# A change to a kernel

A Trainium2 kernel in Tile. Each change is traced through the code before it is run; then its result is given, and at the end why.

## The inputs

From the reference program:

~~~python
D_MODEL = 1024
BATCH = 1
SEQ = 512
DEPTH = 1
DEC_BATCH = 8
DEC_SEQ = 1
PAST_LEN = 2048
PAGE_SIZE = 128
RET_DK = 256
RET_HEADS = D_MODEL // RET_DK
RET_DV = 2 * RET_DK
RET_QK = RET_HEADS * RET_DK
RET_V = RET_HEADS * RET_DV
RET_CHUNK = 128
ROPE_BASE = 10000.0
ATT_GROUPS = ((128, 1), (512, 4), (2048, 16))
N_GROUPS = len(ATT_GROUPS)
ATT_HPG = 4
ATT_HD = 128
ATT_HEADS = N_GROUPS * ATT_HPG
ATT_W = ATT_HEADS * ATT_HD
ATT_OUT = ATT_HPG * ATT_HD
ATT_STREAM_WIN = 128
FFN_HIDDEN = -(-8 * D_MODEL // (3 * 256)) * 256
EPS = 1e-6
IN_WIDTHS = (RET_QK, RET_QK, RET_V, RET_V, ATT_W, ATT_W, ATT_W, D_MODEL, D_MODEL)
IN_TOTAL = sum(IN_WIDTHS)
IN_SPLIT_IDX = tuple(int(c) for c in np.cumsum(IN_WIDTHS)[:-1])
kernel_name = "retnet_longnet_gated_hybrid"
_drawn_inputs = setup_inputs
def setup_inputs(seed: int = 0) -> dict:
    key = jax.random.key(seed)
    ks = jax.random.split(key, 16)
    nrm = jax.random.normal
    f32 = jnp.float32
    return {
        "x_prompt": nrm(ks[0], (BATCH, SEQ, D_MODEL), f32),
        "x_sample": nrm(ks[1], (DEC_BATCH, DEC_SEQ, D_MODEL), f32),
        "state_ret": 0.1 * nrm(ks[2], (DEPTH, DEC_BATCH, RET_HEADS, RET_DK, RET_DV), f32),
        "cache_kv_w128": nrm(ks[3], (DEPTH, DEC_BATCH, min(ATT_GROUPS[0][0], PAST_LEN), 2, ATT_HPG, ATT_HD), f32),
        "cache_kv_w512": nrm(ks[4], (DEPTH, DEC_BATCH, min(ATT_GROUPS[1][0], PAST_LEN), 2, ATT_HPG, ATT_HD), f32),
        "cache_kv_w2048": nrm(ks[5], (DEPTH, DEC_BATCH, min(ATT_GROUPS[2][0], PAST_LEN), 2, ATT_HPG, ATT_HD), f32),
        "ln1_g": 1.0 + 0.02 * nrm(ks[6], (DEPTH, D_MODEL), f32),
        "w_in": nrm(ks[7], (DEPTH, D_MODEL, IN_TOTAL), f32) * D_MODEL ** -0.5,
        "ret_gn_g": 1.0 + 0.02 * nrm(ks[8], (DEPTH, RET_V), f32),
        "w_pa": nrm(ks[9], (DEPTH, RET_V, D_MODEL), f32) * RET_V ** -0.5,
        "w_pb": nrm(ks[10], (DEPTH, ATT_OUT, D_MODEL), f32) * ATT_OUT ** -0.5,
        "w_o": nrm(ks[11], (DEPTH, D_MODEL, D_MODEL), f32) * D_MODEL ** -0.5,
        "ln2_g": 1.0 + 0.02 * nrm(ks[12], (DEPTH, D_MODEL), f32),
        "w_ffn_in": nrm(ks[13], (DEPTH, D_MODEL, 2 * FFN_HIDDEN), f32) * D_MODEL ** -0.5,
        "w_ffn_out": nrm(ks[14], (DEPTH, FFN_HIDDEN, D_MODEL), f32) * FFN_HIDDEN ** -0.5,
        "lnf_g": 1.0 + 0.02 * nrm(ks[15], (D_MODEL,), f32),
    }
def setup_inputs(seed=0):
    import zlib
    import numpy as np
    out = dict(_drawn_inputs(seed))
    spreads = {}
    factors = {'ret_gn_g': 8.0,
     'ln2_g': 4.059,
     'lnf_g': 8.016,
     'cache_kv_w128': 4.132,
     'cache_kv_w512': 4.227,
     'cache_kv_w2048': 4.32}
    for name, (base, spread) in spreads.items():
        noise = np.random.default_rng([zlib.crc32(name.encode()), seed]).standard_normal(out[name].shape)
        drawn = base * np.exp(spread * noise) if base else spread * noise
        out[name] = __import__('jax').numpy.asarray(drawn.astype(out[name].dtype))
    for name, factor in factors.items():
        out[name] = (out[name] * factor).astype(out[name].dtype)
    return out
~~~

## The kernel

This version passes the check below. Parts that the changes do not touch are left out, as marked.

~~~python
from collections import deque
from contextlib import ExitStack
import concourse.bass as bass
import concourse.tile as tile
from concourse import mybir
from concourse._compat import with_exitstack
F32 = mybir.dt.float32
F32R = mybir.dt.float32r
AF = mybir.ActivationFunctionType
ALU = mybir.AluOpType
AX = mybir.AxisListType
PSUM = bass.MemoryType.PSUM
DRAM = bass.MemoryType.DRAM
EPS = 1e-6
T, NS, C, D = 512, 8, 520, 1024
HF, HT = 260, 256
RH, DK, DV = 4, 256, 512
AH, HD = 4, 128
DILS = (1, 4, 16)
NFF = 22
NSUB = 194
CHUNKS = ((0, 8), (8, 8), (16, 6))
LAST = [(c, k) for k0 in (0, 4) for c in range(2) for k in range(k0, min(k0 + 4, 6))]
LAST[8:] = [(0, 4), (1, 4), (0, 5), (1, 5)]
INQ = (6, 7, 9, 10, 11, 13, 14, 15, 17, 18, 19, 21)
FFSEQ = []
for (a_, n_), ahead_ in zip(CHUNKS, (1, 1, 0)):
    FFSEQ += [("in", i_, i_ in INQ) for i_ in range(a_ and a_ + 1, a_ + n_ + ahead_)]
    FFSEQ += [("out", c_, True) for c_ in range(0, 8, 2) if ahead_]
QUADS = {128 + 2 * i_: 4 for i_, e_ in enumerate(FFSEQ) if e_[2]}
GAMMA = [1.0 - 2.0 ** (-5.0 - h) for h in range(RH)]
@with_exitstack
def tile_hybrid_layer(
    ctx: ExitStack,
# ... lines 35 to 37 left out
):
# ... lines 39 to 42 left out
    V, A, G_, PE, SP = nc.vector, nc.scalar, nc.gpsimd, nc.tensor, nc.sync
    cpool = ctx.enter_context(tc.tile_pool(name="cpool", bufs=1))
    wpool = ctx.enter_context(tc.tile_pool(name="wpool", bufs=3))
    bpool = ctx.enter_context(tc.tile_pool(name="bpool", bufs=1))
    dpool = ctx.enter_context(tc.tile_pool(name="dpool", bufs=1, space=DRAM))
    pmain = ctx.enter_context(tc.tile_pool(name="pmain", bufs=2, space=PSUM))
    pside = ctx.enter_context(tc.tile_pool(name="pside", bufs=3, space=PSUM))
    ctx.enter_context(tc.manual_schedule())
    def open_pool(name, side):
        return tc.alloc_tile_pool(name=name, bufs=1, side=side, reuse_waits="tile")
    def halves(ap):
        return ap.rearrange("p (f c) -> p f c", f=2)
    def tokv(ap):
        return halves(ap)[:, :, :HT]
    def smpv(ap):
        return halves(ap)[:, :, HT:HF]
    def tcol(t):
        return t + (4 if t >= HT else 0)
    def f32(ap):
        return ap.bitcast(F32)
    rp = open_pool("rp", "right")
    vec = cpool.tile([128, 40], F32, name="vec")
    warm = cpool.tile([128, 1], F32, name="warm")
# ... lines 66 to 68 left out
    om = rp.tile([128, NS, 32], F32, name="om")
    G_.memset(om, 0.0)
    G_.memset(om.rearrange("p b m -> p (b m)")[:, ::33], 1.0)
    xa = rp.tile([128, 4, C], F32, tag="g", name="xa")
    xb = [rp.tile([128, C], F32, tag="st", bufs=8, name=f"xb{i}") for i in range(4)]
    xraw = [xa[:, k, :] for k in range(4)] + xb
    cst = cpool.tile([128, 276], F32, name="cst")
# ... lines 76 to 80 left out
    g1v, g2v, gfv, gnv = vec[:, 0:8], vec[:, 8:16], vec[:, 16:24], vec[:, 24:40]
    tracks = {"P": deque(), "S": deque(), "Q": deque()}
    pattern = ["P"]
    tick = [0]
    delayed = []
    def later(n, fn):
        delayed.append([n, fn])
    def run_delayed(all_=False):
        for e in list(delayed):
            e[0] -= 1
            if all_ or e[0] <= 0:
                delayed.remove(e)
                e[1]()
    def step(name):
        q = tracks[name]
        while q:
            try:
                next(q[0])
                return
            except StopIteration:
                q.popleft()
    def pump():
        run_delayed()
        for name in pattern[tick[0] % len(pattern)]:
            step(name)
        tick[0] += 1
    def drain(name=None, all_=True):
        for nm in (name,) if name else ("P", "S", "Q"):
            while tracks[nm]:
                run_delayed()
                step(nm)
        if not name:
            run_delayed(True)
    def push(name, gen):
        tracks[name].append(gen)
        return gen
    def finish(name, gen):
        while gen in tracks[name]:
            run_delayed()
            step(name)
    raw, split, qsum = {}, {}, {}
# ... lines 122 to 131 left out
    NRAW = 4
    AHEAD = 5
    def load_sub(s):
        if s < NSUB:
            raw[s] = wpool.tile([128, 1024], F32, tag="raw", bufs=NRAW, name=f"raw{s}")
            SP.dma_start(raw[s], wall[s])
    def left(b):
        kind, s, j = blocks[b]
        if kind == "p":
            return raw[s][:, 512 * j:512 * j + 512]
        w = 128 * QUADS[s]
        t, i = ((s, 1), ("q", 0), (s + 1, 0), (s + 1, 1), ("q", 1), ("q", 0), (s, 0))[j]
        return (qsum[s] if t == "q" else raw[t])[:, i * w:(i + 1) * w]
    def block_sum(b):
# ... lines 146 to 149 left out
        if j == 1:
            qsum[s] = home[0].tile([128, 1024], F32, tag="qq", name=f"qq{s}")
# ... lines 152 to 158 left out
    def block_tiles(b):
        w = 128 * QUADS[blocks[b][1]] if blocks[b][0] == "q" else 512
        split[b] = tuple(wpool.tile([128, 512], F32R, tag=t, bufs=6, name=f"{t}{b}")[:, :w] for t in ("wh", "wl"))
        return split[b]
# ... lines 163 to 166 left out
        def low():
            V.tensor_tensor(l, r, f32(h), op=ALU.subtract)
            kind, s, j = blocks[b]
            if kind == "p" and j == 1:
                load_sub(s + NRAW)
            elif kind == "q" and j == 6:
                load_sub(s + NRAW)
                load_sub(s + 1 + NRAW)
        later(2, low)
    def advance(t):
        while done["add"] < min(t + AHEAD + 2, len(blocks)):
            b = done["add"]
            done["add"] += 1
            block_sum(b)
        while done["hi"] < min(t + AHEAD + 1, len(blocks)):
            b = done["hi"]
            done["hi"] += 1
            block_hi(b)
    tr = rp.tile([128, 2, C], F32, name="tr")
    for s in range(2):
        raw[s] = wpool.tile([128, 1024], F32, tag="raw", bufs=NRAW, name=f"raw{s}")
# ... lines 188 to 202 left out
    def product(pm, n, k, nk, src, fs):
        h, l = split[bid[n // 8, n % 8 // 4]]
        j = n % 4
        wh, wl = h[:, j * 128:(j + 1) * 128], l[:, j * 128:(j + 1) * 128]
        xh, xl = src(k)
        for w, x, first, last in ((wh, xh, k == 0, False), (wh, xl, False, False), (wl, xh, False, k == nk - 1)):
            for f in fs:
                PE.matmul(pm[:, f, :HF], w, x[f] if isinstance(x, tuple) else x[:, f * HF:(f + 1) * HF], start=first, stop=last)
    def begin(n):
        if n % 4 == 0:
            advance(bid[n // 8, n % 8 // 4])
    turn = {"next": 0, "busy": 1}
    def bank_pair(i):
        while True:
            t = pmain.tile([128, 2, 512], F32, tag="pm", name="pm")
            turn["next"] ^= 1
            if turn["next"] != i:
                return t
    def free_pair():
        turn["busy"] ^= 1
        return bank_pair(turn["busy"])
    def unit(nk, src, evac=None):
        pm = free_pair()
        for k in range(nk):
            n = pos[0]
            pos[0] += 1
            begin(n)
            product(pm, n, k, nk, src, (0, 1))
            pump()
        if evac:
            evac(pm[:, :, :HF])
        return pm[:, :, :HF]
    SEVEN = ((0, 0), (1, 3), (0, 4), (2, 1), (0, 5), (1, 2), (0, 6))
# ... lines 236 to 241 left out
        for _ in range(2):
# ... lines 243 to 262 left out
    def sbank(name="sp"):
        return pside.tile([128, 512], F32, tag="s", name=name)
    def abank(name="acc"):
        return pside.tile([128, 512], F32, tag="acc", bufs=1, name=name)
    def pe_T(out, in_, n=128):
        PE.transpose(out, in_, ident[:n, :n])
    BL = 65
    def rstd_rows(pool, ssq, rows, ncol, n, tag):
        v = pool.tile([128, 8], F32, tag=tag + "v", bufs=2, name="v")
        V.tensor_scalar(v[:rows, :ncol], ssq, 1.0 / n, EPS, op0=ALU.mult, op1=ALU.add)
        r = pool.tile([128, 8], F32, tag=tag + "r", bufs=2, name="r")
        G_.tensor_tensor(r[:rows, :ncol], v[:rows, :ncol], mhalf[:rows].to_broadcast([rows, ncol]), op=ALU.pow)
        return r
    def bcast_cols(out, r, rows, ncol):
        for j in range(ncol):
            PE.matmul(out[:, j, :], r[:rows, j:j + 1].to_broadcast([rows, 128]), ident[:rows, :rows],
                      start=True, stop=True)
    X0 = bpool.tile([128, 16, C], F32R, tag="bg", name="X0")
    X = bpool.tile([128, 16, C], F32R, tag="bx", name="X")
    def tmp(name="t"):
        return rp.tile([128, C], F32, tag="t", bufs=6, name=name)
# ... lines 284 to 287 left out
    def x0_split(k):
        A.activation(X0[:, k, :], xraw[k], AF.Copy, scale=g1v[:, k:k + 1])
        V.scalar_tensor_tensor(X0[:, 8 + k, :], xraw[k], g1v[:, k:k + 1], f32(X0[:, k, :]), op0=ALU.mult,
                               op1=ALU.subtract)
# ... lines 292 to 294 left out
    def w_split(s, i):
        (h, l), r = split[2 * s + i], left(2 * s + i)
        A.activation(h, r, AF.Copy)
        V.tensor_tensor(l, r, f32(h), op=ALU.subtract)
# ... lines 299 to 309 left out
    rs1 = rp.tile([128, C], F32, tag="rs", name="rs1")
    sqa = rp.tile([128, 2, C], F32, tag="kth", name="sqa")
# ... lines 312 to 317 left out
        for _ in range(13):
# ... lines 319 to 328 left out
        for _ in range(9):
# ... lines 330 to 335 left out
        for _ in range(6):
# ... lines 337 to 343 left out
    def norm_rot(tens, which):
        for t, rv in ((tens[which], tokv(rs1)), (tens[which + "s"], smpv(rs1))):
            for i in range(2):
                G_.tensor_tensor(halves(t[:, i, :]), halves(t[:, i, :]), rv, op=ALU.mult)
    def gen_xnorm():
        def parts(k, xn):
            A.activation(X[:, k, :], xn, AF.Copy)
            later(2, lambda: V.tensor_tensor(X[:, 8 + k, :], xn, f32(X[:, k, :]), op=ALU.subtract))
# ... lines 352 to 362 left out
    def x0src(k):
        return X0[:, k, :], X0[:, 8 + k, :]
    def xsrc(k):
        return X[:, k, :], X[:, 8 + k, :]
    SCO = (0, 512, 896, 1152)
    scs = [rp.tile([128, 1408], F32R, name=f"sc{i}") for i in range(2)]
    for i in range(2):
        G_.memset(f32(scs[i][:, 1152:1280]), 0.0)
    vd = [dpool.tile([8, DV], F32, name=f"vd{h}") for h in range(RH)]
    before = None
    for h in range(RH):
        Dt = rp.tile([128, T], F32, tag="Dt", bufs=1, name="Dt")
        A.dma_start(Dt, dmat[:, h, :])
        tens = {}
        def rot(which):
            st = {}
            cosv, sinv = halves(tr[:, 0, :]), halves(tr[:, 1, :])
            def ev0(pm):
                a, b = tmp("ra"), tmp("rb")
                V.tensor_tensor(halves(a), pm, cosv, op=ALU.mult)
                V.tensor_tensor(halves(b), pm, sinv, op=ALU.mult)
                st["a"], st["b"] = a, b
            def ev1(pm):
                a, b = st["a"], st["b"]
                full = rp.tile([128, 2, T], F32, tag=which + "T", name=which + "T")
                smp = rp.tile([128, 2, NS], F32, tag=which + "s", bufs=2, name=which + "s")
# ... lines 389 to 391 left out
                V.tensor_tensor(halves(d), pm, cosv, op=ALU.mult)
                for i, (u, w, op) in enumerate(((a, c, ALU.subtract), (b, d, ALU.add))):
                    V.tensor_tensor(halves(full[:, i, :]), tokv(u), tokv(w), op=op)
                    V.tensor_tensor(halves(smp[:, i, :]), smpv(u), smpv(w), op=op)
                if which == "k":
                    V.tensor_scalar(smp, smp, DK ** -0.5, None, op0=ALU.mult)
                tens[which], tens[which + "s"] = full, smp
            return ev0, ev1
        def gen_scores(h, tens, Dt):
            kt = [rp.tile([128, 4, DK], F32R, tag="kt" + i, name="kt" + i) for i in "hl"]
# ... lines 402 to 404 left out
            for x, i in ((q, "h"), (k, "l")):
                p = rp.tile([128, 4, T], F32R, tag="v" + i, bufs=1, name="p" + i)
                hi, lo = p[:, 0:2, :], p[:, 2:4, :]
                A.activation(hi, x, AF.Copy)
                later(3, lambda x=x, hi=hi, lo=lo: V.tensor_tensor(lo, x, f32(hi), op=ALU.subtract))
                parts.append((hi, lo))
                yield
            (qh, ql), (kh, kl) = parts
            for _ in range(3 if h else 8):
                yield
            for jb in range(4):
                n = T - 128 * jb
# ... lines 417 to 419 left out
                for i, (dt, x, y) in enumerate(mm):
                    PE.matmul(sp[:, :T - i0], x[:, dt, jb * 128:(jb + 1) * 128], y[:, dt, i0:], start=i == 0,
                              stop=i == len(mm) - 1)
                yield
                sp = sp[:, jb * 128 - i0:]
                t = tmp("sc")
                o = SCO[jb] + (128 if jb == 3 else 0)
                hi, lo = scs[0][:, o:o + n], scs[1][:, o:o + n]
                V.tensor_tensor(t[:, :n], sp[:, :n], Dt[:, :n], op=ALU.mult)
                A.activation(hi, t[:, :n], AF.Copy)
                later(2, lambda hi=hi, lo=lo, t=t, n=n: V.tensor_tensor(lo, t[:, :n], f32(hi), op=ALU.subtract))
            tens["v"] = [rp.tile([128, 4, DV], F32R, tag="v" + i, bufs=1, name="v" + i) for i in "hl"]
            for jp in range(2):
# ... lines 433 to 442 left out
                for i in range(2):
                    jb = 2 * jp + i
                    V.scalar_tensor_tensor(kt[1][:, jb, :], sp[:, i * 256:(i + 1) * 256], kdec[:, h, jb:jb + 1],
                                           f32(kt[0][:, jb, :]), op0=ALU.mult, op1=ALU.subtract)
        def gen_vT(h, c, vT, tens):
            yield
            sp = sbank()
            for jb in range(4):
                pe_T(sp[:, jb * 128:(jb + 1) * 128], vT[:, tcol(128 * jb):tcol(128 * jb) + 128])
            yield
            spv = sp.rearrange("p (j c) -> p j c", j=4)
            hi, lo = (v[:, :, c * 128:(c + 1) * 128] for v in tens["v"])
            A.activation(hi, spv, AF.Copy)
            yield
            V.tensor_tensor(lo, spv, f32(hi), op=ALU.subtract)
        def gen_out(h, tens):
            v, kt = tens["v"], tens["kt"]
            three = ((0, 0), (0, 1), (1, 0))
            acc = rp.tile([128, T], F32, tag="rs", name="ssa")
            for c in range(4):
                sp = sbank()
                for jb in range(4):
                    i0 = min(jb * 128, HT)
                    for x, y in three:
                        PE.matmul(sp[:, i0:], v[x][:, jb, c * 128:(c + 1) * 128], scs[y][:, SCO[jb]:SCO[jb] + T - i0],
                                  start=jb == 0 and x == y, stop=jb == 3 and x == 1)
                    if jb == 0:
                        yield
                yield
                if c == 0:
                    A.activation(acc, sp, AF.Square)
                else:
                    sq = tmp("sq")
                    A.activation(sq[:, :T], sp, AF.Square)
                    later(2, lambda sq=sq: G_.tensor_tensor(acc, acc, sq[:, :T], op=ALU.add))
                V.scalar_tensor_tensor(tokv(GT[:, 4 * h + c, :]), halves(sp), gnv[:, 4 * h + c:4 * h + c + 1],
                                       tokv(tens["g"][:, c, :]), op0=ALU.mult, op1=ALU.mult)
            tens["gdone"] = True
            for dt in range(2):
                sp = sbank()
                for jb in range(4):
                    for x, y in three:
                        PE.matmul(sp, kt[x][:, jb, dt * 128:(dt + 1) * 128], v[y][:, jb, :], start=jb == 0 and x == y,
                                  stop=jb == 3 and x == 1)
                    if jb % 2:
                        yield
                sf = tmp("sf")
                A.activation(sf[:, :DV], sp, AF.Copy)
                yield
                later(2, lambda sf=sf, dt=dt: SP.dma_start(s_p[0, 0, h, dt * 128:(dt + 1) * 128, :], sf[:, :DV]))
            sp = sbank()
            for j in range(4):
                PE.matmul(sp[:, j:j + 1], acc[:, j * 128:(j + 1) * 128], ones1, start=True, stop=True)
            yield
            r = rstd_rows(rp, sp[:, :4], 128, 4, DV, "gn")
            for _ in range(4):
                yield
            rs = sbank("rs")
            bcast_cols(rs.rearrange("p (j c) -> p j c", c=128), r[:, :4], 128, 4)
            yield
            for c in range(4):
                o = tokv(GT[:, 4 * h + c, :])
                V.tensor_tensor(o, o, halves(rs), op=ALU.mult)
                if c % 2:
                    yield
        def gen_sample(h, tens):
# ... lines 509 to 516 left out
            def load_state(i):
                if i < 2 * NS:
                    sts[i] = rp.tile([128, DV], F32, tag="st", bufs=8, name="st")
                    SP.dma_start(sts[i], state[0, i // 2, h, i % 2 * 128:i % 2 * 128 + 128, :])
            def load_v(b):
                if b < NS:
                    vbs[b] = rp.tile([128, DV], F32, tag="vb", bufs=2, name="vb")
                    SP.dma_start(vbs[b], vd[h][b:b + 1, :].to_broadcast([128, DV]))
            kvs = {}
            def outer(i):
                if i < 2 * NS:
                    b, dt = divmod(i, 2)
                    kvs[i] = tmp("kv")
                    A.activation(kvs[i][:, :DV], vbs[b], AF.Copy, scale=ks[:, dt, b:b + 1])
            ys = {}
            def store(i):
                SP.dma_start(s_s[0, i // 2, h, i % 2 * 128:i % 2 * 128 + 128, :], sts[i])
                later(6, lambda: load_state(i + 8))
            def first(i):
                b = i // 2
                ys[b] = rp.tile([128, DV], F32, tag="y", bufs=4, name="y")
                A.activation(ys[b], sts[i], AF.Copy, scale=qs[:, 0, b:b + 1])
                later(2, lambda: store(i))
            def second(i):
                b = i // 2
                V.scalar_tensor_tensor(ys[b], sts[i], qs[:, 1, b:b + 1], ys[b], op0=ALU.mult, op1=ALU.add)
                later(2, lambda: store(i))
# ... lines 544 to 556 left out
            for i in range(2 * NS):
# ... lines 558 to 562 left out
                later(1, lambda i=i, f=second if dt else first: f(i))
                yield
                if i % 8 == 7:
                    for _ in range(3):
                        yield
                    for bb in range(b - 3, b + 1):
                        j = bb % 4
# ... lines 570 to 580 left out
            os_ = rp.tile([128, 2, 32], F32, tag="os", name="os")
# ... lines 582 to 587 left out
            ss = rp.tile([128, NS], F32, tag="ss", bufs=1, name="ss")
# ... lines 589 to 627 left out
        tens["vs"] = rp.tile([128, 4, NS], F32, tag="vs", bufs=2, name="vs")
        def v_units():
            for c in range(4):
                def ev_v(pm, c=c):
                    vT = tmp("vT")
                    if h == 0:
                        V.tensor_tensor(halves(vT), pm, halves(rs1), op=ALU.mult)
                        V.tensor_copy(halves(tens["vs"][:, c, :]), smpv(vT))
                    else:
                        A.activation(halves(vT), pm, AF.Copy)
                        V.tensor_copy(halves(tens["vs"][:, c, :]), pm[:, :, HT:HF])
                    push("P", gen_vT(h, c, vT, tens))
                unit(8, src, ev_v)
        def g_units():
            while h and not before["gdone"]:
                run_delayed()
                step("P")
            tens["g"] = rp.tile([128, 4, C], F32, tag="g", bufs=1, name="g")
            tens["gs"] = rp.tile([128, 4, NS], F32, tag="gs", bufs=2, name="gs")
            for c in range(4):
                def ev_g(pm, c=c, tens=tens):
                    g = tens["g"][:, c, :]
                    A.activation(halves(g), pm, AF.Silu)
                    later(1, lambda: V.tensor_copy(halves(tens["gs"][:, c, :]), smpv(g)))
                unit(8, xsrc, ev_g)
        def start_sample():
            if h:
                finish("S", gs)
            return push("S", gen_sample(h, tens))
        if h == 0:
            v_units()
            drain("S")
            GT = bpool.tile([128, 16, C], F32, tag="bg", name="GT")
            gs = start_sample()
            g_units()
        elif h < RH - 1:
            g_units()
            v_units()
            gs = start_sample()
        else:
            v_units()
            gs = start_sample()
            g_units()
        push("P", gen_out(h, tens))
        before = tens
        pattern[:] = ["PS", "P", "PS"] if h == RH - 2 else ["P", "S", "P", "PS", "P", "S"]
    SG = {}
    def open_gates(name, w, cs):
        pool = open_pool(name, "left")
        t = pool.tile([128, len(cs), C], F32, name=name + "t")
        for j, c in enumerate(cs):
            SG[w, c] = t[:, j, :]
        return pool
    def gate(c, w):
        def ev_gate(pm, s=SG[w, c]):
            A.activation(halves(s), pm, AF.Tanh, scale=0.5)
            later(1, lambda: V.tensor_scalar(s, s, 0.5, 0.5, op0=ALU.mult, op1=ALU.add))
        unit(8, xsrc, ev_gate)
    gpools = [open_gates("sga", 0, range(7))]
    pattern[:] = ["PS"]
    for c in range(7):
        gate(c, 0)
    drain()
    rp.release()
    gpools.append(open_gates("sgc", 0, (7,)))
    olp = open_pool("olp", "left")
    OT = olp.tile([128, 2, AH, C], F32R, name="OT")
    sT = olp.tile([128, 3, 3, 128], F32, name="sT")
    G_.memset(sT, 0.0)
    srow = olp.tile([128, 3, 2, 128], F32, name="srow")
    Ss = olp.tile([128, 3, 128], F32, name="Ss")
    G_.memset(Ss, 0.0)
    glp = open_pool("glp", "right")
    GA = glp.tile([128, 32, C], F32R, name="GA")
    def gen_gsplit():
        for k in range(16):
            A.activation(GA[:, 2 * k, :], GT[:, k, :], AF.Copy)
            later(1, lambda k=k: V.tensor_tensor(GA[:, 2 * k + 1, :], GT[:, k, :], f32(GA[:, 2 * k, :]), op=ALU.subtract))
            yield
    pattern[:] = ["P"]
# ... lines 708 to 710 left out
        def ev_a(pm, c=c):
            s = halves(SG[0, c])
            V.tensor_tensor(s, s, pm, op=ALU.mult)
# ... lines 714 to 717 left out
    amk = ap.tile([128, 512], F32, name="amk")
# ... lines 719 to 721 left out
    d0 = [dpool.tile([T, 2], F32, name=f"d0{h}") for h in range(AH)]
    cd = [dpool.tile([1, 3 * T], F32, name=f"cd{h}") for h in range(AH)]
    qd = [[dpool.tile([1, NS * HD], F32, name=f"qd{h}{g}") for g in range(3)] for h in range(AH)]
    area = bpool.tile([128, 16 * C], F32, tag="bg", name="area")
    def slot(i):
        return area[:, i * 1024:i * 1024 + 1024]
    swork = [(h, g) for h in range(AH) for g in range(3)]
    vwork = [(g, b) for g in range(3) for b in range(0, NS, 2)]
    VS = (6, 7, 0, 1, 2)
    def load_k(i):
        if i < len(swork):
            h, g = swork[i]
            src = caches[g][0, :, :, 0, h, :].rearrange("b (j d) e -> d j b e", d=DILS[g])[0]
            SP.dma_start(slot(i % 3).rearrange("p (b e) -> p b e", b=NS), src)
    def load_v(i):
        if i < len(vwork):
            g, b = vwork[i]
            src = caches[g][0, b:b + 2, :, 1, :, :].rearrange("b (j d) h e -> d j b (h e)", d=DILS[g])[0]
            SP.dma_start(slot(VS[i % 5]).rearrange("p (u c) -> p u c", u=2), src)
    load_k(0)
    load_k(1)
    def gen_sk(i):
# ... lines 744 to 749 left out
        qr = ap.tile([NS, HD], F32, tag="qr", bufs=2, name="qr")
# ... lines 751 to 756 left out
        for _ in range(8):
# ... lines 758 to 765 left out
    def gen_att(g, h, got, head):
        qT, kT, vT = got[0], got[1], got[2]
        vtok = ap.tile([128, 4, HD], F32, tag="vtok", bufs=2, name="vtok")
        ktok = ap.tile([128, 4, HD], F32, tag="ktok", bufs=2, name="ktok")
        stt = head["st0"] if g == 0 else head["st12"]
        o = 2 * (g - 1) if g else 0
        S = ap.tile([128, 4, 256 if g == 0 else 128], F32, tag=f"S{min(g, 1)}", bufs=1 if g == 0 else 2, name="S")
        ng = ap.tile([128, 4], F32, tag="ng", bufs=2, name="ng")
# ... lines 774 to 816 left out
        def kvout():
            for which, t in ((0, ktok), (1, vtok)):
                if g == 0:
                    SP.dma_start(kvps[g][0, 0, :, which, h, :], t[:, 3, :])
                else:
                    SP.dma_start(kvps[g][0, 0, :, which, h, :].rearrange("(i r) d -> i r d", r=4), t)
# ... lines 823 to 825 left out
        for i0 in range(0, len(parts), 4):
            sp = sbank()
            pt = ap.tile([128, 512], F32, tag="pt", bufs=3, name="pt")
# ... lines 829 to 843 left out
    def gen_combine(h, head, after):
        while after in tracks["P"]:
            yield
        st0, st12, O = head["st0"], head["st12"], head["O"]
        m0 = ap.tile([128, 4, 2], F32, tag="m0", name="m0")
# ... lines 849 to 851 left out
        for _ in range(10):
# ... lines 853 to 855 left out
        M = ap.tile([128, 4, 1], F32, tag="M", name="M")
        V.tensor_tensor(M, ms[0], ms[1], op=ALU.max)
        V.tensor_tensor(M, M, ms[2], op=ALU.max)
        E = ap.tile([128, 3, 4, 1], F32, tag="E", name="E")
# ... lines 860 to 863 left out
        W = ap.tile([128, 3, 4, 1], F32, tag="W", name="W")
# ... lines 865 to 872 left out
        cb = ap.tile([128, 3, T], F32, tag="cb", name="cb")
        SP.dma_start(cd[h].rearrange("o (g p r) -> p (o g) r", g=3, r=4), E.rearrange("p g r o -> p g (r o)"))
        SP.dma_start(cb.rearrange("p g t -> p (g t)"), cd[h].to_broadcast([128, 3 * T]))
        for _ in range(14):
            yield
        def mod4(t):
            return t.rearrange("p (i r) -> p r i", r=4)
        def res(t):
            return t.rearrange("p (r i) -> p r i", r=4)
# ... lines 882 to 895 left out
    def gen_srow(g):
        sp = sbank()
        for i in range(2):
            pe_T(sp[:, i * 128:(i + 1) * 128], sT[:, g, 1 + i, :])
        yield
        A.activation(srow[:, g].rearrange("p i c -> p (i c)"), sp[:, :256], AF.Copy)
        def out():
            for h in range(AH):
                SP.dma_start(kvss[g][0, :, 0, :, h, :], srow[32 * h:32 * h + 8, g])
        later(3, out)
        yield
    pattern[:] = ["PSQ"]
    for h in range(AH):
        head = {"st0": ap.tile([128, 4, 2], F32, tag="st0", bufs=2, name="st0"),
                "st12": ap.tile([128, 4, 4], F32, tag="st12", bufs=2, name="st12"),
                "O": ap.tile([128, 3, T], F32, tag="O", bufs=2, name="O")}
        for g in range(3):
            got = {}
            def ev(pm, i, scale, g=g, h=h, got=got):
                t = ap.tile([128, T], F32, tag="qkv"[i] + "T", bufs=2, name="qkv"[i] + "T")
                if g == 0:
                    A.activation(halves(t), pm[:, :, :HT], AF.Copy, scale=scale)
                else:
                    A.activation(t.rearrange("p (r f i) -> p r f i", r=4, f=2),
                                 pm[:, :, :HT].rearrange("p f (i r) -> p r f i", r=4), AF.Copy, scale=scale)
                V.tensor_scalar(sT[:, g, i, 32 * h:32 * h + 8].rearrange("p (f c) -> p f c", f=2), pm[:, :, HT:HF], scale,
                                None, op0=ALU.mult)
                got[i] = t
# ... lines 924 to 934 left out
    def gen_satt(sa):
# ... lines 936 to 939 left out
        ps = sa.tile([128, 3, 128], F32, name="ps")
        for g in range(3):
            V.tensor_tensor(ps[:, g, :], sT[:, g, 0, :], sT[:, g, 1, :], op=ALU.mult)
        for _ in range(2):
# ... lines 944 to 950 left out
        mx = sa.tile([128, 4], F32, name="mx")
        V.tensor_reduce(mx[:, 0:1], sp[:, :387], AX.X, ALU.max, negate=True)
        Pr = sa.tile([128, 388], F32, name="Pr")
# ... lines 954 to 956 left out
        for _ in range(6):
# ... lines 958 to 965 left out
        for _ in range(3):
# ... lines 967 to 998 left out
    M = bpool.tile([128, 16, C], F32R, tag="bg", name="M")
    for c in range(8):
        def ev_b(pm, c=c):
            s = halves(SG[1, c])
            V.tensor_tensor(s, s, pm, op=ALU.mult)
            G_.tensor_tensor(SG[0, c], SG[0, c], SG[1, c], op=ALU.add)
            later(3, lambda: A.activation(M[:, c, :], SG[0, c], AF.Copy))
            later(6, lambda: V.tensor_tensor(M[:, 8 + c, :], SG[0, c], f32(M[:, c, :]), op=ALU.subtract))
# ... lines 1007 to 1012 left out
    hT = hp.tile([128, 8, C], F32, name="hT")
    rs2 = hp.tile([128, C], F32, name="rs2")
    fp = open_pool("fp", "right")
    home.append(fp)
    X2 = bpool.tile([128, 16, C], F32R, tag="bx", name="X2")
    acc2 = fp.tile([128, C], F32, name="acc2")
    xres = {}
    def ftmp(name):
        return fp.tile([128, C], F32, tag="t", bufs=5, name=name)
    def load_x(c):
        if c < 8:
            xres[c] = ftmp("xr")
            SP.dma_start(xres[c], xT[:, c, :])
    load_x(0)
    load_x(1)
    for c in range(8):
        def ev_o(pm, c=c):
# ... lines 1030 to 1032 left out
            V.tensor_scalar(x2, h, g2v[:, c:c + 1], None, op0=ALU.mult)
            A.activation(X2[:, c, :], x2, AF.Copy)
            later(2, lambda: V.tensor_tensor(X2[:, 8 + c, :], x2, f32(X2[:, c, :]), op=ALU.subtract))
            if c == 0:
                A.activation(acc2, h, AF.Square)
            else:
                sq = ftmp("sq2")
                A.activation(sq, h, AF.Square)
                later(3, lambda: V.tensor_tensor(acc2, acc2, sq, op=ALU.add))
# ... lines 1042 to 1044 left out
    def gen_norm2():
        for _ in range(8):
            yield
        sp = sbank()
        for j in range(8):
            PE.matmul(sp[:BL, j:j + 1], acc2[:, BL * j:BL * j + BL], ones1, start=True, stop=True)
        yield
        r = rstd_rows(fp, sp[:BL, :8], BL, 8, D, "n2")
        yield
        yield
        yield
        for f in range(2):
            sp = sbank()
            bcast_cols(sp[:, :HF].rearrange("p (j c) -> p j c", c=BL), r[:, 4 * f:4 * f + 4], BL, 4)
            V.tensor_copy(rs2[:, f * HF:(f + 1) * HF], sp[:, :HF])
            yield
        normed.append(1)
    pattern[:] = ["P"]
    XP = bpool.tile([128, 2, 4, 4, HF], F32R, tag="bg", name="XP")
    XT = fp.tile([128, 2, 4, 4, HF], F32R, name="XT")
    def gen_factors():
        yield from gen_norm2()
        xs = {}
        def one(c, out):
            x = ftmp("xn")
            V.scalar_tensor_tensor(x, hT[:, c, :], g2v[:, c:c + 1], rs2, op0=ALU.mult, op1=ALU.mult)
            xs[c] = x
            hi, lo = (XP[:, i, c // 2, 1:3, :] if c % 2 else XP[:, i, c // 2, 0::3, :] for i in range(2))
            A.activation(hi, halves(x), AF.Copy)
            later(2, lambda: V.tensor_tensor(lo, halves(x), f32(hi), op=ALU.subtract))
        for c in range(8):
            one(c, None)
            yield
            yield
        for k in range(4):
            x1, x2 = xs.get(2 * k), xs.get(2 * k + 1)
            if k < 3:
                x1, x2 = ftmp("xn"), ftmp("xn")
                for c, x in ((2 * k, x1), (2 * k + 1, x2)):
                    V.scalar_tensor_tensor(x, hT[:, c, :], g2v[:, c:c + 1], rs2, op0=ALU.mult, op1=ALU.mult)
                yield
            t = fp.tile([128, 4, HF], F32, tag="ts", name="ts")
            V.tensor_tensor(t[:, 0, :], x1[:, :HF], x1[:, HF:], op=ALU.subtract)
            V.scalar_tensor_tensor(t[:, 1, :], x2[:, HF:], -1.0, t[:, 0, :], op0=ALU.mult, op1=ALU.subtract)
            V.tensor_tensor(t[:, 2, :], x2[:, HF:], x1[:, HF:], op=ALU.subtract)
            V.scalar_tensor_tensor(t[:, 3, :], t[:, 1, :], -1.0, x2[:, :HF], op0=ALU.mult, op1=ALU.subtract)
            yield
            for j in (0, 2):
                hi, lo = XT[:, 0, k, j:j + 2, :], XT[:, 1, k, j:j + 2, :]
                A.activation(hi, t[:, j:j + 2, :], AF.Copy)
                yield
                V.tensor_tensor(lo, t[:, j:j + 2, :], f32(hi), op=ALU.subtract)
                yield
    def xnsrc(k):
        return tuple((XP[:, i, k // 2, k % 2, :], XP[:, i, k // 2, 2 if k % 2 else 3, :]) for i in range(2))
    def xfactor(i, k, x):
        return XP[:, i, k, x, :] if x < 3 else XT[:, i, k, x - 3, :]
    def ufactor(i, k, x):
        return (UL4 if i else UH4)[:, k, x, :]
    pattern[:] = ["PS"]
    push("P", gen_factors())
    UL = fp.tile([128, 28, HF], F32R, name="UL")
    UF = fp.tile([128, 8, HF], F32, name="UF")
    NP = CHUNKS[2][0]
    NX = 3
    def snaps():
        return [fp.tile([128, 2, HF], F32, tag=t, bufs=b, name=t) for t, b in (("s12", 2), ("s35", 1))]
    def whole(i, t):
        hi, lo = (halves(u[:, i - NP, :]) for u in (UHp, ULp))
        A.activation(hi, t, AF.Copy)
        later(2, lambda: V.tensor_tensor(lo, t, f32(hi), op=ALU.subtract))
    def middle(i, mult):
        if i > NP:
            t = halves(ftmp("fu"))
            mult(t)
            whole(i, t)
            return
        if i == NX - 1:
            rights.append(push("S", right(UF, 0)))
        if i % 2 == 0 and rights:
            finish("S", rights[-1])
        mult(UF[:, 1:3, :] if i % 2 else UF[:, 0::7, :])
        if i % 2 and i > 1:
            rights.append(push("S", right(UF, i % 8 // 2)))
    rights = []
    def right(t, k):
        yield
        V.tensor_tensor(t[:, 3, :], t[:, 0, :], t[:, 7, :], op=ALU.subtract)
        V.scalar_tensor_tensor(t[:, 4, :], t[:, 2, :], -1.0, t[:, 3, :], op0=ALU.mult, op1=ALU.subtract)
        yield
        V.tensor_tensor(t[:, 5, :], t[:, 2, :], t[:, 7, :], op=ALU.subtract)
        V.scalar_tensor_tensor(t[:, 6, :], t[:, 4, :], -1.0, t[:, 1, :], op0=ALU.mult, op1=ALU.subtract)
        yield
        for j, n in ((0, 3), (3, 2), (5, 2)):
            hi, lo = (u[:, k, j:j + n, :] for u in (UH4, UL4))
            A.activation(hi, t[:, j:j + n, :], AF.Copy)
            yield
            yield
            V.tensor_tensor(lo, t[:, j:j + n, :], f32(hi), op=ALU.subtract)
            yield
    def open_u():
        nonlocal UH4, UL4, UHp, ULp
        UH = bpool.tile([128, 28, HF], F32R, tag="bx", name="UH")
        UH4, UL4 = (u.rearrange("p (k x) c -> p k x c", x=7) for u in (UH, UL))
        UHp, ULp = (u.rearrange("p (k f) c -> p k (f c)", f=2) for u in (UH, UL))
    UH4 = UL4 = UHp = ULp = None
    def ffn_in(i):
        s = {}
        def ev_fa(pm, s=s):
            t = ftmp("fa")
            if i < NX:
                V.tensor_tensor(halves(t), pm, halves(rs2), op=ALU.mult)
                A.activation(t, t, AF.Silu)
            else:
                A.activation(halves(t), pm, AF.Silu)
            s["a"] = t
        def ev_fb(pm, i=i, s=s):
            if i < NX:
                t = ftmp("fb")
                V.tensor_tensor(halves(t), pm, halves(rs2), op=ALU.mult)
                pm = halves(t)
            if i == NX - 1:
                open_u()
            middle(i, lambda out: V.tensor_tensor(out, pm, halves(s["a"]), op=ALU.mult))
        src = (lambda k: (X2[:, k, :], X2[:, 8 + k, :])) if i < NX else xnsrc
        pa = unit(8, src, ev_fa if i else None)
        pb = unit(8, src, ev_fb if i else None)
        if i == 0:
            while not normed:
# ... lines 1174 to 1177 left out
    def ffn_in_quad(i):
        s12, s35 = snaps()
        t = ftmp("fa")
        def evac(j, bank):
            if j in (3, 5):
                f = (j - 3) // 2
                V.tensor_tensor(t[:, f * HF:(f + 1) * HF], bank, s12[:, f, :], op=ALU.add)
                if f:
                    A.activation(t, t, AF.Silu)
            elif j == 4:
                later(1, lambda: V.tensor_tensor(s35[:, 0, :], s35[:, 0, :], s35[:, 1, :], op=ALU.add))
            elif j == 6:
                def mult(out):
                    for f, x in ((0, bank), (1, s35[:, 0, :])):
                        V.scalar_tensor_tensor(out[:, f, :], x, -1.0, t[:, f * HF:(f + 1) * HF], op0=ALU.mult, op1=ALU.mult)
                middle(i, mult)
        quad(xfactor, [s12[:, 0, :], s12[:, 1, :], s35[:, 0, :], s35[:, 1, :]], evac)
    def ffn_out(c):
        s12, s35 = snaps()
        h1, h2 = halves(hT[:, c, :]), halves(hT[:, c + 1, :])
        def evac(j, bank):
            if j == 3:
                V.tensor_tensor(h1[:, 0, :], bank, h1[:, 0, :], op=ALU.add)
                later(1, lambda: V.tensor_tensor(h1, h1, s12, op=ALU.add))
            elif j == 4:
                later(1, lambda: V.tensor_tensor(s35[:, 0, :], s35[:, 0, :], s35[:, 1, :], op=ALU.add))
            elif j == 5:
                V.tensor_tensor(h1[:, 1, :], bank, h1[:, 1, :], op=ALU.add)
                V.tensor_tensor(h2[:, 1, :], h2[:, 1, :], s35[:, 0, :], op=ALU.subtract)
            elif j == 6:
                V.tensor_tensor(h2[:, 0, :], h2[:, 0, :], bank, op=ALU.subtract)
        quad(ufactor, [s12[:, 0, :], s12[:, 1, :], s35[:, 0, :], s35[:, 1, :]], evac)
    for kind, i, seven in FFSEQ:
        if kind == "out":
            if i == 0:
                finish("S", rights[-1])
            ffn_out(i)
            continue
        if i == NP + 1:
            whole(NP, UF[:, 0::7, :])
        (ffn_in_quad if seven else ffn_in)(i)
    last = bpool.tile([128, 7 * D], F32, tag="bg", name="last")
    yt = last[:, :4 * D].rearrange("p (j c) -> p j c", j=4)
# ... lines 1221 to 1223 left out
    def fin_T(c, f):
        h = hT[:, c, :]
        sp, sp2 = sbank(), sbank()
        for j in range(2):
            o = f * HF + 128 * j
            pe_T(sp[:, j * 128:(j + 1) * 128], h[:, o:o + 128])
        pe_T(sp2[:4, :128], h[:, f * HF + HT:(f + 1) * HF])
        return sp, sp2
    def fin_ss(f, sq, first):
        for j in range(2):
            PE.matmul(ssb[:, 2 * f + j:2 * f + j + 1], sq[:, 128 * j:128 * j + 128], ones1, start=first and f + j == 0,
                      stop=not first, skip_group_check=True)
        PE.matmul(ssb[:4, 4 + f:5 + f], sq[:, HT:HF], ones1, start=False, stop=not first, skip_group_check=True)
    def fin_g(c, f, sp, sp2):
        cs = slice(c * 128, (c + 1) * 128)
        V.tensor_tensor(yt[:, 2 * f:2 * f + 2, cs], sp[:, :256].rearrange("p (j c) -> p j c", j=2),
                        gb[:, cs][:, None, :].to_broadcast([128, 2, 128]), op=ALU.mult)
        V.tensor_tensor(ys[:, f, cs], sp2[:4, :128], gb[:4, cs], op=ALU.mult)
    def fin_sum(c, fs):
        o = slice(HF * fs[0], HF * fs[-1] + HF)
        if c == 0:
            A.activation(ssa[:, o], hT[:, c, o], AF.Square)
        else:
            sq = ftmp("sqf")[:, :HF * len(fs)]
            A.activation(sq, hT[:, c, o], AF.Square)
            later(2, lambda: V.tensor_tensor(ssa[:, o], ssa[:, o], sq, op=ALU.add))
    def gen_final(c, fs=(0, 1)):
        for f in fs:
            a = fin_T(c, f)
            yield
            fin_g(c, f, *a)
            yield
    def finals(c, fs=(0, 1)):
        fin_sum(c, fs)
        later(2, lambda: push("P", gen_final(c, fs)))
# ... lines 1259 to 1277 left out
    def usrc(k):
        return UHp[:, k, :], ULp[:, k, :]
    def ev_f(pm, c, f=None):
        fs = slice(None) if f is None else slice(f, f + 1)
        h = halves(hT[:, c, :])[:, fs]
        V.tensor_tensor(h, pm, h, op=ALU.add)
# ... lines 1284 to 1298 left out
        unit(nk, usrc, lambda pm, c=c: ev_f(pm, c))
# ... lines 1300 to 1326 left out
_OUTS = [(1, 512, 1024), (8, 1, 1024), (1, 1, 4, 256, 512), (1, 8, 4, 256, 512),
# ... lines 1328 to 1354 left out
def _tiles(w):
    k, n = w.shape
    return w.reshape(k // 128, 128, n // 128, 128).transpose(2, 0, 1, 3)
# ... lines 1358 to 1373 left out
    def quad(w1, w2):
        w = np.stack([w1, w2]).reshape(2, 4, 2, 128, 128)
        return [w[1, :, 1], w[0, :, 0], w[1, :, 0], w[0, :, 1]]
# ... lines 1377 to 1389 left out
    xp, xs = f["x_prompt"][0], f["x_sample"][:, 0]
# ... lines 1391 to 1398 left out
def kernel(**inputs):
    import numpy as np
    import concourse.bacc as bacc
    from concourse.bass_utils import run_bass_kernel_spmd
    arrays = _layout(np, inputs)
    nc = bacc.Bacc("TRN2", target_bir_lowering=False, num_devices=1, dynamic_dma_scratch_size=1024)
    args = [nc.dram_tensor(n, a.shape, mybir.dt.from_np(a.dtype), kind="ExternalInput").ap() for n, a in arrays.items()]
    args += [nc.dram_tensor(f"out{i}", s, F32, kind="ExternalOutput").ap() for i, s in enumerate(_OUTS)]
    with tile.TileContext(nc) as tc:
        tile_hybrid_layer(tc, *args)
    r = run_bass_kernel_spmd(nc, [arrays], core_ids=[0])
    return tuple(r.results[0][f"out{i}"] for i in range(len(_OUTS)))
~~~

## The check

Each version is built for the chip and then run in the instruction-level simulator with its race detector on. The run must end, and the outputs must be finite and agree with the reference within bounds. A version can fail by a data race, a semaphore race, a deadlock, NaN or inf, wrong values, a read of memory that it has not written, or a refusal by the build. The simulator fills memory that was never written with NaN and refuses most reads of bytes that still belong to an earlier tile. Tile gives a tile its slot at its first write; tiles of one tag take their slots in the order in which the code first writes them, while other ready work may be reordered; a deadlock over slots is found when the kernel is built.

## Change 1, to the kernel above

~~~diff
--- before.py
+++ after.py
@@ -22,12 +22,13 @@
 CHUNKS = ((0, 8), (8, 8), (16, 6))
 LAST = [(c, k) for k0 in (0, 4) for c in range(2) for k in range(k0, min(k0 + 4, 6))]
 LAST[8:] = [(0, 4), (1, 4), (0, 5), (1, 5)]
-INQ = (6, 7, 9, 10, 11, 13, 14, 15, 17, 18, 19, 21)
+INQ = (7, 8, 9, 11, 12, 13, 15, 16, 17, 19, 20, 21)
 FFSEQ = []
 for (a_, n_), ahead_ in zip(CHUNKS, (1, 1, 0)):
     FFSEQ += [("in", i_, i_ in INQ) for i_ in range(a_ and a_ + 1, a_ + n_ + ahead_)]
     FFSEQ += [("out", c_, True) for c_ in range(0, 8, 2) if ahead_]
 QUADS = {128 + 2 * i_: 4 for i_, e_ in enumerate(FFSEQ) if e_[2]}
+SCW = (8, 7, 7, 6)
 GAMMA = [1.0 - 2.0 ** (-5.0 - h) for h in range(RH)]
 @with_exitstack
 def tile_hybrid_layer(
@@ -410,7 +411,7 @@
                 parts.append((hi, lo))
                 yield
             (qh, ql), (kh, kl) = parts
-            for _ in range(3 if h else 8):
+            for _ in range(SCW[h]):
                 yield
             for jb in range(4):
                 n = T - 128 * jb
@@ -479,6 +480,7 @@
                                        tokv(tens["g"][:, c, :]), op0=ALU.mult, op1=ALU.mult)
             tens["gdone"] = True
             for dt in range(2):
+                yield
                 sp = sbank()
                 for jb in range(4):
                     for x, y in three:
@@ -563,7 +565,7 @@
                 later(1, lambda i=i, f=second if dt else first: f(i))
                 yield
                 if i % 8 == 7:
-                    for _ in range(3):
+                    for _ in range(5):
                         yield
                     for bb in range(b - 3, b + 1):
                         j = bb % 4
@@ -670,7 +672,7 @@
             g_units()
         push("P", gen_out(h, tens))
         before = tens
-        pattern[:] = ["PS", "P", "PS"] if h == RH - 2 else ["P", "S", "P", "PS", "P", "S"]
+        pattern[:] = ["PS", "PS", "P", "PS"] if h == RH - 2 else ["P", "S", "P", "PS", "P", "S"]
     SG = {}
     def open_gates(name, w, cs):
         pool = open_pool(name, "left")
@@ -1074,8 +1076,8 @@
             later(2, lambda: V.tensor_tensor(lo, halves(x), f32(hi), op=ALU.subtract))
         for c in range(8):
             one(c, None)
-            yield
-            yield
+            for _ in range(4):
+                yield
         for k in range(4):
             x1, x2 = xs.get(2 * k), xs.get(2 * k + 1)
             if k < 3:
@@ -1083,15 +1085,19 @@
                 for c, x in ((2 * k, x1), (2 * k + 1, x2)):
                     V.scalar_tensor_tensor(x, hT[:, c, :], g2v[:, c:c + 1], rs2, op0=ALU.mult, op1=ALU.mult)
                 yield
+                yield
             t = fp.tile([128, 4, HF], F32, tag="ts", name="ts")
             V.tensor_tensor(t[:, 0, :], x1[:, :HF], x1[:, HF:], op=ALU.subtract)
             V.scalar_tensor_tensor(t[:, 1, :], x2[:, HF:], -1.0, t[:, 0, :], op0=ALU.mult, op1=ALU.subtract)
+            yield
             V.tensor_tensor(t[:, 2, :], x2[:, HF:], x1[:, HF:], op=ALU.subtract)
             V.scalar_tensor_tensor(t[:, 3, :], t[:, 1, :], -1.0, x2[:, :HF], op0=ALU.mult, op1=ALU.subtract)
+            yield
             yield
             for j in (0, 2):
                 hi, lo = XT[:, 0, k, j:j + 2, :], XT[:, 1, k, j:j + 2, :]
                 A.activation(hi, t[:, j:j + 2, :], AF.Copy)
+                yield
                 yield
                 V.tensor_tensor(lo, t[:, j:j + 2, :], f32(hi), op=ALU.subtract)
                 yield
@@ -1104,11 +1110,11 @@
     pattern[:] = ["PS"]
     push("P", gen_factors())
     UL = fp.tile([128, 28, HF], F32R, name="UL")
-    UF = fp.tile([128, 8, HF], F32, name="UF")
+    UF = {}
     NP = CHUNKS[2][0]
     NX = 3
     def snaps():
-        return [fp.tile([128, 2, HF], F32, tag=t, bufs=b, name=t) for t, b in (("s12", 2), ("s35", 1))]
+        return [fp.tile([128, 2, HF], F32, tag=t, bufs=b, name=t) for t, b in (("s12", 1), ("s35", 1))]
     def whole(i, t):
         hi, lo = (halves(u[:, i - NP, :]) for u in (UHp, ULp))
         A.activation(hi, t, AF.Copy)
@@ -1119,29 +1125,37 @@
             mult(t)
             whole(i, t)
             return
+        if i % 2 == 0:
+            if len(rights) > 1:
+                finish("S", rights[-2])
+            UF[i // 2] = fp.tile([128, 4, HF], F32, tag="uf", bufs=2, name="uf")
+        t = UF[i // 2]
+        mult(t[:, 1:3, :] if i % 2 else t[:, 0::3, :])
         if i == NX - 1:
-            rights.append(push("S", right(UF, 0)))
-        if i % 2 == 0 and rights:
-            finish("S", rights[-1])
-        mult(UF[:, 1:3, :] if i % 2 else UF[:, 0::7, :])
-        if i % 2 and i > 1:
-            rights.append(push("S", right(UF, i % 8 // 2)))
+            rights.append(push("S", right(UF[0], 0)))
+        if i % 2 and i > NX - 1:
+            rights.append(push("S", right(t, i % 8 // 2)))
     rights = []
-    def right(t, k):
-        yield
-        V.tensor_tensor(t[:, 3, :], t[:, 0, :], t[:, 7, :], op=ALU.subtract)
-        V.scalar_tensor_tensor(t[:, 4, :], t[:, 2, :], -1.0, t[:, 3, :], op0=ALU.mult, op1=ALU.subtract)
-        yield
-        V.tensor_tensor(t[:, 5, :], t[:, 2, :], t[:, 7, :], op=ALU.subtract)
-        V.scalar_tensor_tensor(t[:, 6, :], t[:, 4, :], -1.0, t[:, 1, :], op0=ALU.mult, op1=ALU.subtract)
-        yield
-        for j, n in ((0, 3), (3, 2), (5, 2)):
+    def right(b, k):
+        yield
+        t = fp.tile([128, 4, HF], F32, tag="us", name="us")
+        V.tensor_tensor(t[:, 0, :], b[:, 0, :], b[:, 3, :], op=ALU.subtract)
+        yield
+        V.scalar_tensor_tensor(t[:, 1, :], b[:, 2, :], -1.0, t[:, 0, :], op0=ALU.mult, op1=ALU.subtract)
+        yield
+        V.tensor_tensor(t[:, 2, :], b[:, 2, :], b[:, 3, :], op=ALU.subtract)
+        yield
+        V.scalar_tensor_tensor(t[:, 3, :], t[:, 1, :], -1.0, b[:, 1, :], op0=ALU.mult, op1=ALU.subtract)
+        yield
+        for x, j, n in ((b[:, 0:3], 0, 3), (t[:, 0:2], 3, 2), (t[:, 2:4], 5, 2)):
             hi, lo = (u[:, k, j:j + n, :] for u in (UH4, UL4))
-            A.activation(hi, t[:, j:j + n, :], AF.Copy)
-            yield
-            yield
-            V.tensor_tensor(lo, t[:, j:j + n, :], f32(hi), op=ALU.subtract)
-            yield
+            A.activation(hi, x, AF.Copy)
+            yield
+            if k < 3:
+                yield
+            V.tensor_tensor(lo, x, f32(hi), op=ALU.subtract)
+            if k < 3:
+                yield
     def open_u():
         nonlocal UH4, UL4, UHp, ULp
         UH = bpool.tile([128, 28, HF], F32R, tag="bx", name="UH")
@@ -1214,7 +1228,7 @@
             ffn_out(i)
             continue
         if i == NP + 1:
-            whole(NP, UF[:, 0::7, :])
+            whole(NP, UF[NP // 2][:, 0::3, :])
         (ffn_in_quad if seven else ffn_in)(i)
     last = bpool.tile([128, 7 * D], F32, tag="bg", name="last")
     yt = last[:, :4 * D].rearrange("p (j c) -> p j c", j=4)
~~~

### Trace

1. The hunks, in order.
 - Constants: `INQ` gets another set of 12 indices, and `SCW = (8, 7, 7, 6)` is new. These touch `FFSEQ`, `QUADS` and the choice between `ffn_in` and `ffn_in_quad`.
 - `gen_scores`: the wait becomes `SCW[h]`, where it was 8, 3, 3, 3.
 - `gen_out`: one `yield` before each `sbank()` of the state product.
 - `gen_sample`: five yields where there were three.
 - `pattern` for `h == RH - 2`: four entries.
 - `gen_factors`: more yields after `one`, after the `xn` pair, between the `ts` rows and after the A copies. Tags `t` (5 slots), `ts` (1), tiles `XP`, `XT`.
 - `UF` becomes a dict of `[128, 4, HF]` tiles, tag `uf`, 2 slots. `s12` falls to one slot.
 - `middle` and `right` are rewritten; `right` gets tag `us`, 1 slot. `whole(NP, ...)` reads `UF[NP // 2]`.

2. `INQ`. `FFSEQ` is in 0..8, out ×4, in 9..16, out ×4, in 17..21: 30 entries. The quad set still has 12 members, so the numbers of seven-product and plain entries do not change, and `128 + 2 * i_` still gives two sub-tiles per entry. Does the host weight packing follow? `_layout` is left out; the printed `QUADS` derives from `FFSEQ`, and nothing printed names the old indices. No finding.

3. `gen_scores`, `gen_out`, `gen_sample`. `tens["v"]` is set inside `gen_scores`, and `gen_vT` is pushed on the same track `P`. `step` runs only `q[0]`, so a longer wait delays `gen_vT` with it and cannot reverse them. The yield in `gen_out` precedes `sp = sbank()`, so no bank is open across it. `before["gdone"]` is still set ahead of that yield. The later `drain()` empties every track before `rp.release()`. Parts of `gen_sample` are left out; the added yields sit outside its printed first/second steps. These close as far as printed.

4. `middle` and `right`: are the values the same? Old rows 0, 7 become rows 0, 3, through `t[:, 0::3, :]`. Old t3 = t0 − t7 becomes us0 = b0 − b3. Old t4 = −t2 − t3 becomes us1 = −b2 − us0. Old t5 = t2 − t7 becomes us2 = b2 − b3. Old t6 = −t4 − t1 becomes us3 = −us1 − b1. The copies go to x = 0..2, 3..4, 5..6 of `UH4` and `UL4`. All match.

5. Slots of `uf`, by hand. i=0: `UF[0]`. i=2: `UF[1]`, then R0 is pushed. i=3: R1 is pushed. i=4: `len(rights)` is 2, R0 is finished, and `UF[2]` takes `UF[0]`'s slot, whose last reads are in R0. i=6: R1 is finished, `UF[3]`. i=8: R2 is finished, `UF[4]`; then `finish("S", rights[-1])` ends R3 before `ffn_out(0)`. i=9 pushes R4 with k = 9 % 8 // 2 = 0. i=16: R6 is finished, `UF[8]`; R7 is finished at the second `ffn_out(0)`. i=17: `UF[16 // 2]` rows 0 and 3 were written at i=16. Does R0 write `UH4` before it exists? `open_u()` runs at i=2 ahead of `middle`. `us` has one slot, and the single S queue ends each R before the next begins. No fault.

6. `s12` with one slot. `quad` is partly left out. The printed reads of `s12` are at j = 3 and 5 (in) or one pump after j = 3 (out), all before the j = 6 evacuation that ends its own quad. A next quad's snapshot comes after its own products. Nothing printed shows a read after that.

7. When is `XP` ready? Take the steps of `gen_factors` from its push, with an empty P queue. `gen_norm2` yields 8 + 1 + 3 + 2 = 14 times, so the fifteenth pump runs `normed.append(1)` and `one(0)`. Call that step 0. `ffn_in(0)` has 16 pumps, so it ends at step 1; `ffn_in(1)` ends at 17, `ffn_in(2)` at 33, `ffn_in(3)` at 49. `one(c)` now runs at step 4c: `one(7)` at 28, its low part at about 30. The first reader of `XP` is `ffn_in(3)` through `xnsrc`, after step 33. `XT` needs 32 + 3·11 + 9 = 74 steps; quad 7 begins near step 97. Both are written in time.

8. Tag `t` with `bufs=5`: does the slower generator hold more slots together? In the old code at the end of `ffn_in(1)`, step 17, k = 0 allocated its pair at 16 and read it at 17, so only `xs[6]`, `xs[7]` and `fa` were still to be read when `fb` came. At the end of `ffn_in(2)` the k = 2 pair had been read at step 29. Both fit.

9. The same count now. After `one(7)` at 28, four yields lead to step 32: k = 0 makes two `ftmp("xn")` and writes them, then yields twice. Step 33 only passes the second yield. The first `ts` row, which reads them, is at step 34. Step 33 is the last pump of `ffn_in(2)`'s second unit, and `evac` follows it at once: `ev_fb` with i = 2 < NX does `t = ftmp("fb")` and `V.tensor_tensor(halves(t), pm, halves(rs2), ...)`.

10. Who holds the five slots there? `xs[6]` and `xs[7]` are read at k = 3 (`x1, x2 = xs.get(2 * k), ...`). `fa` of i = 2 was made one unit earlier and is read by `halves(s["a"])` in the `mult` after `fb`. `x1` and `x2` of k = 0 are read at steps 34 and 35. That is five live tiles, and `fb` is the sixth.

11. Can any of them free first? Every remaining read is a VectorE instruction written after `fb`'s write: the `mult` reads `fb` itself, and the `ts` rows come with the next unit. The Trainium skill states that the VectorE queue is strict FIFO, so in the written order `fb` waits for a slot that only later instructions on its own queue release. Would a one-step shift in the count help? If normed came only in the while loop, the unit would end at step 32, with the pair again unread. Could the `ts` rows be moved ahead? They do not depend on `fb`, so a scheduler that reorders could free the pair; the kernel enters `tc.manual_schedule()`, which points to the written order.

12. The remaining place, later pairs of `xn`: k = 1 at step 43, read from 45, alongside `xs[6]`, `xs[7]` and `fa` of i = 3, makes five, which fits. `fb` is absent from i = 3 on. k = 2 at 54 is read by 57, when the next `fa` comes. Those close.

13. Weighing: the `uf`, `us` and `s12` rewrite is consistent. The extra yields in `gen_factors` leave six tiles of tag `t` needed with five slots at `ev_fb` of i = 2. The likely result is a cycle over slots found at build. The doubt is whether the builder may move the `ts` rows forward.

Verdict before the run: it deadlocks (chance of passing: 21 in 100).

### Result

The version deadlocked.

~~~text
DeadlockException: Deadlock detected!
Tile raw140_11491 (needed by I-11492, InstDMACopy from kernel.py::138) is waiting for a slot of tag 'raw' of pool 'wpool' (bufs=4); all of that tag's slots are held by raw136_11206, raw137_11276, raw138_11346, raw139_11416.
Tile fb_11466 (needed by I-11467, InstTensorTensor from kernel.py::1178) is waiting for a slot of tag 't' of pool 'fp' (bufs=5); all of that tag's slots are held by fa_11395, xn_11386, xn_11424, xn_11456, xn_11457.
Tile pm_11547 (needed by I-11551, InstMatmult from kernel.py::211) is waiting for a slot of tag 'pm' (without tag= or offset=, a tile's tag is its name) of pool 'pmain' (bufs=2); all of that tag's slots are held by pm_11398, pm_11471.
If the tiles on a line above must be live at the same time, raise bufs= for their tag or give some of them another tag.
  line 1421, in kernel: with tile.TileContext(nc) as tc:
~~~

## Trying a fix

Steps 9 to 11 found it: `fb_11466` is the sixth tile of tag `t`; `fa_11395`, `xn_11386` (`xs[6]`), `xn_11424` (`xs[7]`) and k = 0's `xn_11456`, `xn_11457` hold the five slots. That pair should come after `ev_fb` of i = 2.

~~~diff
--- before.py
+++ after.py
@@ -1079,4 +1079,6 @@
             for _ in range(4):
                 yield
+        for _ in range(2):
+            yield
         for k in range(4):
             x1, x2 = xs.get(2 * k), xs.get(2 * k + 1)
~~~

The k = 0 pair moves from step 32 to 34, behind the last `fb`, which then makes four live tiles. Later pairs come at 45 and 56 and are read by 48 and 59, so `xs[6]`, `xs[7]`, the pair and one `fa` make at most five. `XT` ends near step 76, before quad 7 near 97. No space is added. The remaining risk is a fault in the `uf`, `us` and `s12` rewrite or in left-out lines that the deadlock hid. Chance of passing: 84 in 100.

The patched version passed the check.

The run confirms that `fb` finds a slot once the k = 0 pair comes two steps later, and that the rest of the change passes with it; the patched version was not run on a chip. The patch cures the fault and keeps all the added yields. It gives up two steps of lead for `XT`. The forecast's counts hold. No run tested `uf`, `us` or `s12` alone.

## Why change 1 failed

The rule that decides is one slot per live tile, released only after all its readers: a write that needs a sixth tile of a five-slot tag cannot wait for readers that stand behind it on its own engine's queue. The code and the message show it. Before the change, the k = 0 pair was wholly read by the pump that ends `ffn_in(1)`, before `fb` was needed.

On a chip. The build stops while the instructions are being ordered, so no program exists and nothing reaches a chip.

The trace in hindsight. The verdict was right, and steps 9 to 11 decided it: the pair written at 32, `fb` after 33, the first read at 34. The message lists exactly the five holders of step 10. Recounts agree with 11 steps for each of k = 0 to 2 and the end at 74; in the patched version the end is at 76.

The result settles the doubt in steps 11 and 13: the builder did not move the `ts` rows ahead of `fb`. Step 2 rested on the left-out `_layout`, step 3 on parts of `gen_sample`, and step 6 on the left-out part of `quad`. The failing build tested none of their values; the patched version keeps those hunks and passed with them together.

To carry over. When yields are added to a generator that shares a slot tag with evacuations of matmul units, count the live tiles of that tag at each evacuation, including tiles kept in a dict for a later trip, and check that no read that must free the slot stands behind the new tile's first write on the same engine's queue, or waits in any other way for that write.
